# A change to a kernel

A Trainium2 kernel in Tile. Each change is traced through the code before it is run; then its result is given, and at the end why.

## The inputs

From the reference program:

~~~python
D_MODEL = 1024
BATCH = 1
SEQ = 512
DEPTH = 2
CONV_WIDTH = 512
CONV_GROUPS = 8
CONV_K = 3
MLA_HEADS = 8
MLA_Q_LORA = 256
MLA_KV_LORA = 128
MLA_NOPE = 64
MLA_ROPE = 32
MLA_V = 64
MLA_QK = MLA_NOPE + MLA_ROPE
ROPE_THETA = 10000.0
DIL_PATTERNS = ((128, 1), (512, 4), (2048, 16))
DIL_GROUPS = len(DIL_PATTERNS)
DIL_HEADS = 8
DIL_HEAD_DIM = 64
DIL_WIDTH = DIL_HEADS * DIL_HEAD_DIM
N_BRANCH = 3
Q_BLOCK = 128
EPS = 1e-6
SPLIT_SIZES = ((CONV_WIDTH,) * 4
               + (MLA_Q_LORA, MLA_KV_LORA, MLA_ROPE, MLA_HEADS * MLA_V)
               + (DIL_GROUPS * DIL_WIDTH,) * 3 + (DIL_WIDTH,)
               + (N_BRANCH * D_MODEL,))
SPLIT_POINTS = tuple(int(v) for v in np.cumsum(SPLIT_SIZES)[:-1])
N_IN = int(sum(SPLIT_SIZES))
kernel_name = 'hybrid_gatedconv_mla_dilated_layer'
_drawn_inputs = setup_inputs
def setup_inputs(seed: int = 0) -> dict:
    key = jax.random.key(seed)
    ks = jax.random.split(key, 18)
    f32 = jnp.float32
    def nrm(k, shape, scale):
        return jax.random.normal(k, shape, f32) * scale
    def gain(k, shape):
        return 1.0 + 0.02 * jax.random.normal(k, shape, f32)
    Ld = DEPTH
    return {
        'x': jax.random.normal(ks[0], (BATCH, SEQ, D_MODEL), f32),
        'norm_g': gain(ks[1], (Ld, D_MODEL)),
        'w_in': nrm(ks[2], (Ld, D_MODEL, N_IN), D_MODEL ** -0.5),
        'b_gate': nrm(ks[3], (Ld, N_BRANCH * D_MODEL), 0.1),
        'conv_w': nrm(ks[4], (Ld, CONV_K, CONV_WIDTH), CONV_K ** -0.5),
        'conv_b': nrm(ks[5], (Ld, CONV_WIDTH), 0.02),
        'q_a_norm_g': gain(ks[6], (Ld, MLA_Q_LORA)),
        'w_uq': nrm(ks[7], (Ld, MLA_Q_LORA, MLA_HEADS * MLA_QK), MLA_Q_LORA ** -0.5),
        'kv_a_norm_g': gain(ks[8], (Ld, MLA_KV_LORA)),
        'w_ukv': nrm(ks[9], (Ld, MLA_KV_LORA, MLA_HEADS * (MLA_NOPE + MLA_V)), MLA_KV_LORA ** -0.5),
        'mla_q_norm_g': gain(ks[10], (Ld, MLA_QK)),
        'mla_k_norm_g': gain(ks[11], (Ld, MLA_QK)),
        'dil_q_norm_g': gain(ks[12], (Ld, DIL_GROUPS, DIL_HEAD_DIM)),
        'dil_k_norm_g': gain(ks[13], (Ld, DIL_GROUPS, DIL_HEAD_DIM)),
        'w_out_a': nrm(ks[14], (Ld, CONV_WIDTH, D_MODEL), CONV_WIDTH ** -0.5),
        'w_out_b': nrm(ks[15], (Ld, MLA_HEADS * MLA_V, D_MODEL), (MLA_HEADS * MLA_V) ** -0.5),
        'w_out_c': nrm(ks[16], (Ld, DIL_WIDTH, D_MODEL), DIL_WIDTH ** -0.5),
        'w_o': nrm(ks[17], (Ld, D_MODEL, D_MODEL), D_MODEL ** -0.5),
    }
def setup_inputs(seed=0):
    import zlib
    import numpy as np
    out = dict(_drawn_inputs(seed))
    spreads = {}
    factors = {'norm_g': 2.786,
     'b_gate': 3.067,
     'conv_b': 5.87,
     'q_a_norm_g': 8.0,
     'kv_a_norm_g': 8.0,
     'mla_q_norm_g': 8.0,
     'mla_k_norm_g': 8.0,
     'dil_q_norm_g': 8.0,
     'dil_k_norm_g': 8.0}
    for name, (base, spread) in spreads.items():
        noise = np.random.default_rng([zlib.crc32(name.encode()), seed]).standard_normal(out[name].shape)
        drawn = base * np.exp(spread * noise) if base else spread * noise
        out[name] = jnp.asarray(drawn.astype(out[name].dtype))
    for name, factor in factors.items():
        out[name] = (out[name] * factor).astype(out[name].dtype)
    return out
~~~

## The kernel

This version passes the check below. Parts that the changes do not touch are left out, as marked.

~~~python
from contextlib import ExitStack
from itertools import chain
import concourse.bass as bass
import concourse.tile as tile
from concourse import mybir
from concourse._compat import with_exitstack
F32 = mybir.dt.float32
F32R = mybir.dt.float32r
I32 = mybir.dt.int32
AF = mybir.ActivationFunctionType
ALU = mybir.AluOpType
AX = mybir.AxisListType
P = 128
S = 512
D = 1024
KD = D // P
NCH = S // P
DEPTH = 2
N_IN = 11168
EPS = 1e-6
MLA_SCALE = 96 ** -0.5
FAR = 1e30
HIGHEST = 3e38
W_AHEAD = 250
C8, C2, W_RAW, W_BUF = 2, 39, 5, 5
F_LORA, F_P1, F_P2, F_MLA, F_TAIL, N_TAIL = 27, 6, 15, 1.5, 5.0, 28
NV_POOL, N_WAKE = 1, 11
LAG, PV_LAG, T_LAG, T_GAP = 2, 2, 15, 4
P1_AT, P2_AT = (0, 8, 16), (6, 14, 22)
L_STEPS = ((5, 7, 8), (2, 4, 8))
DIL_A, DIL_GAP, DIL_B, DIL_C = 8, 32, 3, 2
A_AFTER = (3, 4, 6, 7)
C_AB, C_AC, C_AX, C_AZ = 0, 512, 1024, 1536
C_LORA, W_LORA = 2048, 416
C_BZ, C_DIL, C_CZ, C_GATE = 2464, 2976, 7584, 8096
O_NORM, O_BG, O_CW, O_CB = 0, 8, 32, 44
O_QA, O_KVA, O_MQ, O_MK, O_DQ, O_DK, N_PRM = 48, 50, 51, 52, 53, 56, 59
@with_exitstack
def hybrid_kernel(ctx: ExitStack, tc: tile.TileContext, a: dict):
    nc = tc.nc
    cp = ctx.enter_context(tc.tile_pool(name="cp", bufs=1))
    hp = ctx.enter_context(tc.tile_pool(name="hp", bufs=1))
    wp = ctx.enter_context(tc.tile_pool(name="wp", bufs=4))
    sp = ctx.enter_context(tc.tile_pool(name="sp", bufs=2))
    dp = ctx.enter_context(tc.tile_pool(name="dp", bufs=2, space=bass.MemoryType.DRAM))
    pp = ctx.enter_context(tc.tile_pool(name="pp", bufs=2, space=bass.MemoryType.PSUM))
    ctx.enter_context(tc.manual_schedule(engines={mybir.EngineType.PE}))
    uid = [0]
    wlast = [None]
    def nm(s):
        uid[0] += 1
        return f"{s}_{uid[0]}"
    def psum(tag):
        return pp.tile([P, 512], F32, tag=tag, name=nm(tag), bufs=1 if tag in ("pv", "p1") else 2)
    def t8(shape, dt=F32):
        return sp.tile(shape, dt, tag="c8", name=nm("c8"), bufs=C8)
    def t2(shape, dt=F32):
        return sp.tile(shape, dt, tag="c2", name=nm("c2"), bufs=C2)
    def small(shape, tag, bufs=2):
        return sp.tile(shape, F32, tag=tag, name=nm(tag), bufs=bufs)
    ident = cp.tile([P, P], F32, name="ident")
    mask = cp.tile([P, S], F32, name="mask")
    cos2 = cp.tile([P, NCH, 32], F32, name="cos2")
    sin2 = cp.tile([P, NCH, 32], F32, name="sin2")
    ones = cp.tile([P, 1], F32, name="ones")
    nc.vector.memset(ones, 1.0)
    def load_constants():
        nc.sync.dma_start(ident, a["ident"])
        nc.sync.dma_start(mask, a["mask"])
        nc.sync.dma_start(cos2, a["cos2"])
        nc.sync.dma_start(sin2, a["sin2"])
    hhi = hp.tile([P, KD, S], F32R, name="hhi")
    hlo = hp.tile([P, KD, S], F32R, name="hlo")
    def rsqrt(y, v, shape):
        sh = sp.tile(shape, I32, tag="rs_i", name=nm("rs_i"), bufs=3)
        t = sp.tile(shape, F32, tag="rs_t", name=nm("rs_t"), bufs=3)
        nc.vector.tensor_scalar(out=sh, in0=v.bitcast(I32), scalar1=1, scalar2=None, op0=ALU.logical_shift_right)
        nc.vector.tensor_scalar(out=y.bitcast(I32), in0=sh, scalar1=-1, scalar2=0x5F3759DF, op0=ALU.mult, op1=ALU.add)
        for _ in range(3):
            nc.vector.scalar_tensor_tensor(out=t, in0=y, scalar=-0.5, in1=v, op0=ALU.mult, op1=ALU.mult)
            nc.vector.tensor_tensor(out=t, in0=t, in1=y, op=ALU.mult)
            nc.vector.scalar_tensor_tensor(out=y, in0=t, scalar=1.5, in1=y, op0=ALU.add, op1=ALU.mult)
    def split_weights(n, dmas, parts=1):
        with tc.high_priority(offset=max(0, min(W_AHEAD, tc.cur_priority - base[0]))):
            raw = wp.tile([P, 1024], F32, tag="wraw", name=nm("wraw"), bufs=W_RAW)
            for lo_, hi_, view, src in dmas:
                wlast[0] = nc.sync.dma_start(view(raw[:, lo_:hi_]), src)
            hi = wp.tile([P, 1024], F32R, tag="whi", name=nm("whi"), bufs=W_BUF)
            lo = wp.tile([P, 1024], F32R, tag="wlo", name=nm("wlo"), bufs=W_BUF)
            for i in range(parts):
                c = slice(i * n // parts, (i + 1) * n // parts)
                nc.scalar.copy(hi[:, c], raw[:, c])
                nc.vector.tensor_sub(lo[:, c], raw[:, c], hi[:, c])
        return hi, lo
    def mm3(out, lhs, rhs, start, stop):
        nc.tensor.matmul(out, lhs[0], rhs[0], start=start, stop=False)
        nc.tensor.matmul(out, lhs[0], rhs[1], start=False, stop=False)
        nc.tensor.matmul(out, lhs[1], rhs[0], start=False, stop=stop)
    def after_weights(dma):
        tc.add_manual_dep(dma.ins, wlast[0].ins.name,
                          mybir.DependencyInfo(mybir.DependencyClass.NoSync, mybir.DependencyReason.DATA),
                          reason="not before it is needed")
    def proj_t(wsrc, box, X=None):
        hi, lo = split_weights(1024, [(0, 1024, lambda t: t.rearrange("p (k n) -> p k n", k=KD), wsrc)])
        ps = psum("pj")
        for k in range(KD):
            cs = slice(k * P, (k + 1) * P)
            rhs = (X["hi"][k], X["lo"][k]) if X else (hhi[:, k], hlo[:, k])
            mm3(ps, (hi[:, cs], lo[:, cs]), rhs, k == 0, k == KD - 1)
            yield
        box.append(ps)
    def proj_n(wq, width, evac):
        for c in range(NCH):
            ps = psum("pj")
            for k in range(KD):
                hi, lo = wq[k // 2]
                cs = slice((k % 2) * width, (k % 2 + 1) * width)
                mm3(ps[:, :width], (of_class(hhi[:, k], c), of_class(hlo[:, k], c)), (hi[:, cs], lo[:, cs]), k == 0, k == KD - 1)
                if k == KD - 1:
                    evac(c, ps)
                yield
    def drain(g):
        for _ in g:
            pass
    def advance(g, n):
        for _ in range(n):
            if next(g, "end") == "end":
                return
    def tok_nat(c):
        return slice(c * P, (c + 1) * P)
    def to_chunks(t, r):
        return t.rearrange("p (c x) -> p x c", c=NCH)[:, 32 * r:32 * r + 32]
    def of_class(t, r):
        return t[:, r * P:(r + 1) * P]
    def split_to(hi, lo, src):
        nc.scalar.copy(hi, src)
        nc.vector.tensor_sub(lo, src, hi)
    x_dram = a["xT"].rearrange("(k p) t -> p k t", p=P)
    out_dram = a["out"].rearrange("(k p) t -> p k t", p=P)
    x_src = x_dram
    def load_params(l, later=False):
        prm = small([P, N_PRM], "prm")
        ropeg = small([P, 2, 32], "ropeg")
        for dma in (nc.sync.dma_start(prm, a["prm"][l]), nc.sync.dma_start(ropeg, a["ropeg"][l])):
            if later:
                after_weights(dma)
        return prm, ropeg
    def new_x():
        return {"x": [], "hi": [], "lo": [], "acc": small([P, S], "acc", 1)}
    def take_chunk(X, k, prm):
        src = X["x"][k]
        hi, lo = t2([P, S], F32R), t2([P, S], F32R)
        X["hi"].append(hi)
        X["lo"].append(lo)
        g = prm[:, O_NORM + k:O_NORM + k + 1]
        if k == 0:
            nc.scalar.activation(X["acc"], src, AF.Square)
        else:
            sq = t2([P, S])
            nc.scalar.activation(sq, src, AF.Square)
            nc.vector.tensor_add(X["acc"], X["acc"], sq)
        nc.scalar.activation(hi, src, AF.Copy, scale=g)
        nc.vector.scalar_tensor_tensor(out=lo, in0=src, scalar=g, in1=hi, op0=ALU.mult, op1=ALU.subtract)
    wake = t2([P, P])
    nc.gpsimd.memset(wake, 1.0)
    ps = psum("tr")
    for _ in range(N_WAKE):
        nc.tensor.matmul(ps[:, :P], wake, wake, start=True, stop=True)
    X = new_x()
    base = [1 << 40]
    for l in range(DEPTH):
        w_in = a["w_in"][l].rearrange("(k p) n -> p k n", p=P)
        last = l == DEPTH - 1
        lat = t8([P, NCH, W_LORA])
        pl = [psum("sc"), psum("sc"), psum("pv"), psum("p1")]
        wl = {}
        def lora_w(k):
            n = W_LORA
            dmas = [(0, 2 * n, lambda t: t.rearrange("p (k n) -> p k n", k=2), w_in[:, k:k + 2, C_LORA:C_LORA + n])]
            wl[k // 2] = split_weights(2 * n, dmas)
        def lora(k0, k1):
            for k in range(k0, k1):
                if k // 2 not in wl:
                    lora_w(k)
                hi, lo = wl[k // 2]
                cs = slice((k % 2) * W_LORA, (k % 2 + 1) * W_LORA)
                for c in range(NCH):
                    mm3(pl[c][:, :W_LORA], (of_class(X["hi"][k], c), of_class(X["lo"][k], c)),
                        (hi[:, cs], lo[:, cs]), k == 0, k == KD - 1)
        def row_scale():
            psv = psum("tr")
            for c in range(NCH):
                nc.tensor.matmul(psv[:, c:c + 1], of_class(X["acc"], c), ones, start=True, stop=True)
            v = small([P, NCH], "nv")
            r = small([P, NCH], "nr")
            nc.vector.tensor_scalar(out=v, in0=psv[:, :NCH], scalar1=1.0 / D, scalar2=EPS, op0=ALU.mult, op1=ALU.add)
            rsqrt(r, v, [P, NCH])
            return r
        n0, n1, n2 = L_STEPS[l]
        if l == 0:
            with tc.manual_schedule(engines={mybir.EngineType.Activation, mybir.EngineType.DVE, mybir.EngineType.SP}):
                n = W_LORA
                raw = wp.tile([P, 1024], F32, tag="wraw", name=nm("wraw"), bufs=W_RAW)
                halves = [slice(i * n, (i + 1) * n) for i in range(2)]
                nc.sync.dma_start(raw[:, halves[0]], w_in[:, 0, C_LORA:C_LORA + n])
                X["x"].append(t2([P, S]))
                nc.sync.dma_start(X["x"][0], x_dram[:, 0])
                prm = small([P, N_PRM], "prm")
                nc.sync.dma_start(prm, a["prm"][0])
                nc.sync.dma_start(raw[:, halves[1]], w_in[:, 1, C_LORA:C_LORA + n])
                x0 = X["x"][0]
                g0 = prm[:, O_NORM:O_NORM + 1]
                X["hi"].append(t2([P, S], F32R))
                X["lo"].append(t2([P, S], F32R))
                nc.scalar.activation(X["hi"][0], x0, AF.Copy, scale=g0)
                nc.vector.scalar_tensor_tensor(out=X["lo"][0], in0=x0, scalar=g0, in1=X["hi"][0],
                                               op0=ALU.mult, op1=ALU.subtract)
                whi = wp.tile([P, 1024], F32R, tag="whi", name=nm("whi"), bufs=W_BUF)
                wlo = wp.tile([P, 1024], F32R, tag="wlo", name=nm("wlo"), bufs=W_BUF)
                for c in halves:
                    split_to(whi[:, c], wlo[:, c], raw[:, c])
                wl[0] = whi, wlo
                nc.scalar.activation(X["acc"], x0, AF.Square)
                for k in range(1, KD):
                    for i in (k,) if k < 6 else (6, 7) if k == 6 else ():
                        X["x"].append(t2([P, S]))
                        nc.sync.dma_start(X["x"][i], x_dram[:, i])
                    if k == 2:
                        ropeg = small([P, 2, 32], "ropeg")
                        nc.sync.dma_start(ropeg, a["ropeg"][0])
                    take_chunk(X, k, prm)
                    if k % 2 == 0:
                        lora_w(k)
                load_constants()
                lora(0, n0)
                r = row_scale()
        else:
            lora(0, n0)
            r = row_scale()
        lora(n0, n1)
        psr = psum("tr")
        for c in range(NCH):
            nc.tensor.matmul(of_class(psr, c), r[:, c:c + 1].to_broadcast([P, P]), ident, start=True, stop=True)
        for k in range(KD):
            h32 = t2([P, S])
            nc.vector.scalar_tensor_tensor(out=h32, in0=X["x"][k], scalar=prm[:, O_NORM + k:O_NORM + k + 1],
                                           in1=psr, op0=ALU.mult, op1=ALU.mult)
            nc.scalar.copy(hhi[:, k], h32)
            nc.vector.tensor_sub(hlo[:, k], h32, hhi[:, k])
        lora(n1, n2)
        if l == 0:
            base[0] = tc.cur_priority
            psr_sb = t2([P, S])
            nc.scalar.copy(psr_sb, psr)
        prm2 = small([P, 24 + 4], "prm2")
        nc.vector.tensor_scalar(out=prm2[:, 0:24], in0=prm[:, O_BG:O_BG + 24], scalar1=0.5, scalar2=None, op0=ALU.mult)
        nc.vector.tensor_scalar(out=prm2[:, 24:27], in0=prm[:, O_DQ:O_DQ + 3], scalar1=-0.125, scalar2=None, op0=ALU.mult)
        nc.vector.tensor_scalar(out=prm2[:, 27:28], in0=prm[:, O_MQ:O_MQ + 1], scalar1=-MLA_SCALE, scalar2=None, op0=ALU.mult)
        rt = small([P, 2, 2, NCH, 32], "rt", 1)
        for i in range(2):
            g = ropeg[:, i].unsqueeze(1).to_broadcast([P, NCH, 32])
            nc.vector.tensor_tensor(out=rt[:, i, 0], in0=cos2, in1=g, op=ALU.mult)
            nc.vector.tensor_tensor(out=rt[:, i, 1], in0=sin2, in1=g, op=ALU.mult)
        ss = small([P, 12], "lss")
        junk = t2([P, S])
        for c in range(NCH):
            nc.scalar.activation(lat[:, c], pl[c][:, :W_LORA], AF.Copy, scale=r[:, c:c + 1])
            for i, (b, e) in enumerate(((0, 256), (256, 384))):
                nc.scalar.activation(junk[:, b:e], lat[:, c, b:e], AF.Square, accum_out=ss[:, 4 * i + c:4 * i + c + 1])
        kraw = small([P, NCH, 32], "kraw", 1)
        kscr = dp.tile([S, 32], F32, tag="kscr", name=nm("kscr"))
        nc.sync.dma_start(kscr.rearrange("(r p) d -> p r d", p=P), lat[:, :, 384:416])
        nc.sync.dma_start(kraw, kscr.rearrange("(p c) d -> p c d", p=P))
        for c in range(NCH):
            nc.scalar.activation(junk[:, 0:32], kraw[:, c], AF.Square, accum_out=ss[:, 8 + c:9 + c])
        lv = small([P, 8], "lv")
        lr = small([P, 8], "lr")
        nc.vector.tensor_scalar(out=lv[:, 0:4], in0=ss[:, 0:4], scalar1=1.0 / 256, scalar2=EPS, op0=ALU.mult, op1=ALU.add)
        nc.vector.tensor_scalar(out=lv[:, 4:8], in0=ss[:, 4:8], scalar1=1.0 / 128, scalar2=EPS, op0=ALU.mult, op1=ALU.add)
        rsqrt(lr, lv, [P, 8])
        for c in range(NCH):
            nc.vector.tensor_scalar(out=lat[:, c, 0:256], in0=lat[:, c, 0:256], scalar1=lr[:, c:c + 1], scalar2=None, op0=ALU.mult)
            nc.vector.tensor_scalar(out=lat[:, c, 256:384], in0=lat[:, c, 256:384], scalar1=lr[:, 4 + c:5 + c], scalar2=None, op0=ALU.mult)
        def rope(dst, src, which, shape):
            ta = rt[:, which, 0]
            tb = rt[:, which, 1]
            if len(shape) == 4:
                ta = ta.unsqueeze(2).to_broadcast(shape)
                tb = tb.unsqueeze(2).to_broadcast(shape)
            tt = t2([P, 2] + shape[1:])
            t0, t1 = tt[:, 0], tt[:, 1]
            nc.vector.tensor_tensor(out=t0, in0=src, in1=ta, op=ALU.mult)
            nc.vector.tensor_tensor(out=t1, in0=src, in1=tb, op=ALU.mult)
            nc.vector.tensor_add(dst[..., 0:16], t0[..., 0:16], t1[..., 16:32])
            nc.vector.tensor_add(dst[..., 16:32], t0[..., 16:32], t1[..., 0:16])
        kpe = small([P, NCH, 32], "kpe", 1)
        rope(kpe, kraw, 1, [P, NCH, 32])
        cqh, cql = [], []
        def lora_t():
            for f in range(3):
                ps = psum("tr")
                for c in range(NCH):
                    nc.tensor.transpose(to_chunks(ps, c), lat[:, c, f * P:(f + 1) * P], ident)
                hi, lo = t2([P, S], F32R), t2([P, S], F32R)
                cqh.append(hi)
                cql.append(lo)
                g = prm[:, O_QA + f:O_QA + f + 1]
                nc.scalar.activation(hi, ps, AF.Copy, scale=g)
                nc.vector.scalar_tensor_tensor(out=lo, in0=ps, scalar=g, in1=hi, op0=ALU.mult, op1=ALU.subtract)
                yield
        half_y = {}
        def gate_y(y, which, f, zs):
            if (which, f) not in half_y:
                half_y[which, f] = zs
                return
            zs = half_y[which, f] if zs is None else zs
            nc.vector.scalar_tensor_tensor(out=y[f], in0=y[f], scalar=0.5, in1=zs, op0=ALU.mult, op1=ALU.mult)
        ob = {}
        w_uq = a["w_uq"][l].rearrange("(k p) n -> p k n", p=P)
        w_ukv = a["w_ukv"][l]
        mla = {}
        def mla_prep_w(p):
            o = 0 if p % 2 else 768
            dmas = [(o, o + 256, lambda t: t, w_ukv[:, p * 256:(p + 1) * 256])]
            if p % 2 == 0:
                dmas.insert(0, (0, 768, lambda t: t.rearrange("p (k n) -> p k n", k=2),
                                w_uq[:, :, p * 192:(p + 2) * 192]))
            mla[p] = {"w": split_weights(o + 256, dmas)}
        def mla_p1(p):
            m = mla[p]
            hi, lo = m["w"]
            even = p % 2 == 0
            if even:
                m["q"] = t8([P, NCH, 384])
                m["rq"] = small([P, 24], "s24c")
                s2 = small([P, 24], "s24a")
                v2 = small([P, 24], "s24b")
                r2 = m["rq"]
            else:
                m["q"], m["rq"] = mla[p - 1]["q"], mla[p - 1]["rq"]
                s2 = small([P, 24], "s24a")
                v2 = small([P, 24], "s24b")
# ... lines 343 to 346 left out
            for c in range(NCH):
                tk = tok_nat(c)
                if even:
                    ps = psum("p1")
                    for k in range(2):
                        cs = slice(k * 384, (k + 1) * 384)
                        mm3(ps[:, :384], (cqh[k][:, tk], cql[k][:, tk]), (hi[:, cs], lo[:, cs]), k == 0, k == 1)
                    nc.scalar.copy(natq[:, c], ps[:, :384])
                    sq = t2([P, 384])
                    nc.scalar.activation(sq, natq[:, c], AF.Square)
                    nc.vector.reduce_sum(s2[:, 4 * c:4 * c + 4], sq.rearrange("p (h d) -> p h d", h=4), axis=AX.X)
                    yield
                ps = psum("p1")
                mm3(ps[:, :256], (cqh[2][:, tk], cql[2][:, tk]), (hi[:, o:o + 256], lo[:, o:o + 256]), True, True)
                nc.scalar.copy(m["kv"][c // 2][:, c % 2], ps[:, :256])
                if c < NCH - 1:
                    yield
            halves = [t.rearrange("p c (h d) -> p c h d", h=2) for t in m["kv"]]
            sk = t2([P, NCH, 2, 64])
            for i in range(2):
                nc.scalar.activation(sk[:, 2 * i:2 * i + 2], halves[i][:, :, :, 0:64], AF.Square)
            nc.vector.reduce_sum(s2[:, 16:24], sk.rearrange("p c h d -> p (c h) d"), axis=AX.X)
            kv_ = s2[:, 16:24].rearrange("p (c h) -> p c h", h=2)
            nc.vector.tensor_tensor(out=kv_, in0=kv_, in1=ss[:, 8:12].unsqueeze(2).to_broadcast([P, NCH, 2]), op=ALU.add)
            f = slice(0 if even else 16, 24)
            nc.vector.tensor_scalar(out=v2[:, f], in0=s2[:, f], scalar1=1.0 / 96, scalar2=EPS, op0=ALU.mult, op1=ALU.add)
            rsqrt(r2[:, f], v2[:, f], [P, 24 - f.start])
            hq = slice(2 * (p % 2), 2 * (p % 2) + 2)
            nq = natq.rearrange("p c (h d) -> p c h d", h=4)[:, :, hq]
            rope(nq[:, :, :, 64:96], nq[:, :, :, 64:96], 0, [P, NCH, 2, 32])
            rq = m["rq"][:, 0:16].rearrange("p (c h) -> p c h", h=4)[:, :, hq].unsqueeze(3)
            nc.vector.tensor_tensor(out=nq, in0=nq, in1=rq.to_broadcast([P, NCH, 2, 96]), op=ALU.mult)
            vhl = []
            for i in range(2):
                vt = t2([P, 2, 2, P], F32R)
                v_ = halves[i][:, :, :, 64:128]
                nc.scalar.copy(vt[:, :, :, 0:64], v_)
                nc.gpsimd.tensor_sub(vt[:, :, :, 64:128], v_, vt[:, :, :, 0:64])
                vhl += [vt[:, 0], vt[:, 1]]
# ... lines 386 to 388 left out
                nc.vector.tensor_tensor(out=halves[i][:, :, :, 64:96],
                                        in0=kpe[:, 2 * i:2 * i + 2].unsqueeze(2).to_broadcast([P, 2, 2, 32]),
                                        in1=rk.to_broadcast([P, 2, 2, 32]), op=ALU.mult)
            m.update(vhl=vhl, qk=[])
            yield
        def mla_p2(p):
            m = mla[p]
            for h in range(2):
                qk = []
                m["qk"].append(qk)
                for i in range(2):
                    ps = psum("p1" if i else "tr")
                    for c in range(NCH):
                        o = (2 * (p % 2) + h) * 96
                        src = m["kv"][c // 2][:, c % 2, h * P:h * P + 96] if i else m["q"][:, c, o:o + 96]
                        nc.tensor.transpose(ps[:96, tok_nat(c)], src, ident)
                    g = prm[:96, O_MK:O_MK + 1] if i else prm2[:96, 27:28]
                    hi, lo = t2([P, S], F32R), t2([P, S], F32R)
                    qk += [hi, lo]
# ... lines 408 to 413 left out
        def mla_scores(n):
# ... lines 415 to 421 left out
            st = small([P, 4], "mst", 6)
            nc.vector.tensor_tensor_reduce(pr[:, :n_], ps[:, :n_], mask[:, S - n_:], op0=ALU.add, op1=ALU.min,
                                           scale=1.0, scalar=HIGHEST, accum_out=st[:, 0:1])
            nc.scalar.activation(pr[:, :n_], pr[:, :n_], AF.Exp, bias=st[:, 0:1], scale=-1.0, accum_out=st[:, 2:3])
            nc.vector.reciprocal(st[:, 3:4], st[:, 2:3])
            nc.gpsimd.tensor_scalar(out=pr[:, :n_], in0=pr[:, :n_], scalar1=st[:, 3:4], scalar2=1.0, op0=ALU.mult, op1=ALU.mult)
            mp[n] = pr
        def mla_trans(n):
# ... lines 430 to 438 left out
            for j in range(0, c + 1, 2):
                e = min(2, c + 1 - j)
                src = pst[:, j * P:(j + e) * P].rearrange("p (j q) -> p j q", q=P)
                split_to(pt[0][j // 2][:, 0:e, qs], pt[1][j // 2][:, 0:e, qs], src)
        def mla_pv(i):
# ... lines 444 to 456 left out
            tmp = t2([P, 256])
            nc.scalar.copy(tmp[own], po[oth, 0:256])
            if p not in ob:
                ob[p] = t2([P, S])
# ... lines 461 to 465 left out
        def mla_main():
            prep = iter(())
            def more():
                if next(prep, "end") is None:
                    yield False
            for n in range(32 + LAG + PV_LAG + 1):
                for p in range(1, 4):
                    if n == P1_AT[p - 1]:
                        drain(prep)
                        mla_prep_w(p)
                        prep = mla_p1(p)
                    if n == P2_AT[p - 1]:
                        drain(prep)
                        prep = mla_p2(p)
                if n < 32:
                    mla_scores(n)
                    yield n >= N_TAIL
                yield from more()
                if 0 <= n - LAG < 32:
                    mla_trans(n - LAG)
                    yield n >= N_TAIL
                yield from more()
                i = n - LAG - PV_LAG
                if 0 <= i < 32 and i % 2 == 1:
# ... lines 490 to 494 left out
        def dil_unit(u):
            p, g = u // 3, u % 3
            m = dil.setdefault(p, {"qkt": [], "v": [None] * 3, "nat": [None] * 3})
            if m["nat"][g] is None:
                m["nat"][g] = sp.tile([P, NCH, 256], F32, tag="c4", name=nm("c4"), bufs=3)
            return m, p, g
        def dil_block(b):
            u0 = b // 3 * 4
            pieces = [(u0 + i // 3, i % 3) for i in range(b % 3 * 4, b % 3 * 4 + 4)]
            for u, s in pieces:
                m, p, g = dil_unit(u)
                if s == 2:
                    m["v"][g] = t2([P, NCH, P])
                    if g == 0:
                        m["bias"] = sp.tile([P, 2, S], F32, tag="bias", name=nm("bias"), bufs=1)
                        after_weights(nc.sync.dma_start(m["bias"], a["bias"][2 * p:2 * p + 2].rearrange("h p n -> p h n")))
            runs = []
            for i, (u, s) in enumerate(pieces):
                if runs and runs[-1][1] == u:
                    runs[-1][3] += 1
                else:
                    runs.append([i, u, s, 1])
            wq = []
            for q in range(4):
                dmas = []
                for i, u, s, n in runs:
                    c0 = u % 3 * 512 + u // 3 * P
                    if n == 1:
                        dmas.append((0, 1024, lambda t, i=i: t.rearrange("p (k n) -> p k n", k=2)[:, :, i * P:i * P + P],
                                     w_dil[:, 2 * q:2 * q + 2, s, c0:c0 + P]))
                        continue
                    for k in range(2):
                        o = k * 512 + i * P
                        dmas.append((o, o + n * P, lambda t, n=n: t.rearrange("p (s n) -> p s n", s=n),
                                     w_dil[:, 2 * q + k, s:s + n, c0:c0 + P]))
                wq.append(split_weights(1024, dmas))
            def evac(c, ps):
                for i, u, s, n in runs:
                    m, p, g = dil_unit(u)
                    nqk = min(n, 2 - s) if s < 2 else 0
                    if nqk:
                        nc.scalar.copy(m["nat"][g][:, c, s * P:(s + nqk) * P], ps[:, i * P:(i + nqk) * P])
                    if nqk < n:
                        nc.scalar.copy(m["v"][g][:, c], ps[:, (i + nqk) * P:(i + n) * P])
            yield from proj_n(wq, 512, evac)
            for u, s in pieces:
                if s == 2 and u % 3 == 0:
                    vt = dil[u // 3]["v"][0]
                    vscr = dp.tile([S, P], F32, tag="vscr", name=nm("vscr"))
                    nc.sync.dma_start(vscr.rearrange("(r p) d -> p r d", p=P), vt)
                    nc.sync.dma_start(vt, vscr.rearrange("(p c) d -> p c d", p=P))
                if s == 1:
                    dil_norm(u)
        def dil_norm(u):
# ... lines 549 to 553 left out
            for c in (0, 2):
                sq = t2([P, 2, 256])
                nc.scalar.activation(sq, nat[:, c:c + 2], AF.Square)
                nc.vector.reduce_sum(s2[:, 4 * c:4 * c + 8], sq.rearrange("p c (h d) -> p (c h) d", d=64), axis=AX.X)
            nc.vector.tensor_scalar(out=v2, in0=s2, scalar1=1.0 / 64, scalar2=EPS, op0=ALU.mult, op1=ALU.add)
            rsqrt(r2, v2, [P, 16])
# ... lines 560 to 564 left out
        def dil_t(p, g):
# ... lines 566 to 568 left out
            for i in range(2):
                ps = psum("p1" if i else "tr")
                for c in range(NCH):
                    dst = to_chunks(ps, c) if g == 0 else ps[:, tok_nat(c)]
                    nc.tensor.transpose(dst, nat[:, c, i * P:(i + 1) * P], ident)
                gg = prm2[:, 24 + g:25 + g] if i == 0 else prm[:, O_DK + g:O_DK + g + 1]
                if g == 0:
                    st = [t2([P, S], F32R) for _ in range(2)]
# ... lines 577 to 593 left out
        def dil_scores(p):
# ... lines 595 to 599 left out
            for g, c0, c1 in ((0, 0, 2), (0, 2, 4), (1, 0, 4), (2, 0, 4)):
# ... lines 601 to 632 left out
                for dst, src, b, mc, _ in blocks:
                    nc.vector.tensor_tensor_reduce(dst, src, b, op0=ALU.add, op1=ALU.min,
                                                   scale=1.0, scalar=HIGHEST, accum_out=mc)
                for dst, _, _, mc, sc_ in blocks:
                    nc.scalar.activation(dst, dst, AF.Exp, bias=mc, scale=-1.0, accum_out=sc_)
                for h in range(2):
                    m["pr"][h].append(pcs[h])
                yield
        def dil_weights(p):
            m = dil[p]
            e0, e12 = m["e0"], m["e12"]
            scr = dp.tile([S, 8], F32, tag="scr", name=nm("scr"))
            nc.sync.dma_start(scr.rearrange("(r p) v -> p r v", p=P), e12.rearrange("p r g h v -> p r (g h v)"))
            en = small([P, NCH, 2, 2, 2], "en")
            nc.sync.dma_start(en.rearrange("p c g h v -> p (c g h v)"), scr.rearrange("(p c) v -> p (c v)", p=P))
            mm = small([P, NCH, 2], "jm")
            nc.vector.tensor_tensor(out=mm, in0=e0[:, :, :, 0], in1=en[:, :, 0, :, 0], op=ALU.min)
            nc.vector.tensor_tensor(out=mm, in0=mm, in1=en[:, :, 1, :, 0], op=ALU.min)
            wt = small([P, 3, NCH, 2], "jw")
            for g in range(3):
# ... lines 653 to 668 left out
            scr2 = dp.tile([S, 4], F32, tag="scr2", name=nm("scr2"))
            nc.sync.dma_start(scr2.rearrange("(p c) v -> p (c v)", p=P), w12.rearrange("p c g h -> p (c g h)"))
            nc.sync.dma_start(w12p.rearrange("p r g h -> p r (g h)"), scr2.rearrange("(r p) v -> p r v", p=P))
            m["pt"] = []
            m["w"] = w0, w12p
        def dil_scale(p, h):
            m = dil[p]
            w0, w12p = m["w"]
            pr = m["pr"][h]
            for c in range(NCH):
                o = (c % 2) * 256 + (0 if c else P)
                pb = pr[c // 2][:, o:(c % 2) * 256 + 256]
                nc.vector.tensor_scalar(out=pb, in0=pb, scalar1=w0[:, c, h:h + 1], scalar2=None, op0=ALU.mult)
            for g in range(2):
                for c in range(NCH):
                    pb = pr[2 + g][:, tok_nat(c)]
                    nc.vector.tensor_scalar(out=pb, in0=pb, scalar1=w12p[:, c, g, h:h + 1], scalar2=None, op0=ALU.mult)
        def dil_trans(p, h):
# ... lines 687 to 707 left out
            pt.append(t2([P, S]))
            nc.scalar.copy(pt[-1], pst)
            pt.append(p2)
            yield
        def dil_pv(p):
# ... lines 713 to 716 left out
            for g in range(3):
# ... lines 718 to 722 left out
                            out = po[hs[h]].rearrange("d (a c) -> d c a", c=NCH)[:, c:c + n // P]
                            rhs = pt[c // 2][:, (c % 2) * 256:(c % 2) * 256 + n]
                        else:
                            out, rhs = of_class(po[hs[h]], c), pt[1 + g][:, tok_nat(c)]
                        nc.tensor.matmul(out, vs[g][:, c, hs[h]], rhs, start=(g == 0 and c == 0),
                                         stop=(g == 2 and c == 3), skip_group_check=True)
                if g == 2:
                    oc[p] = t2([P, S])
                    nc.scalar.copy(oc[p], po)
                    gate_y(oc, "c", p, None)
                yield
        def dil_main(p):
            for _ in dil_scores(p):
                yield DIL_A
            dil_weights(p)
            yield DIL_GAP
            for h in range(2):
                dil_scale(p, h)
            for h in range(2):
                for _ in dil_trans(p, h):
                    yield DIL_B
            for _ in dil_pv(p):
                yield DIL_C
        def silu2(ps):
            th = t2([P, S])
            nc.scalar.activation(th, ps, AF.Tanh, scale=0.5)
            nc.vector.scalar_tensor_tensor(out=th, in0=th, scalar=1.0, in1=ps, op0=ALU.add, op1=ALU.mult)
            return th
        def z_tile(col, src, which, f):
            box = []
            yield from proj_t(w_in[:, :, col + f * P:col + (f + 1) * P], box)
            zs = silu2(box[0])
            gate_y(src, which, f, zs)
        ya = {}
        def conv_tile(f):
            def proj(col, X=None):
                box.clear()
                yield from proj_t(w_in[:, :, col + f * P:col + (f + 1) * P], box, X)
            def cw(tap):
                return prm[:, O_CW + tap * 4 + f:O_CW + tap * 4 + f + 1]
            box = []
            ac = t2([P, S])
            cv = ya[f] = t2([P, S])
            raw_x = l == 0 and f == 0
            yield from proj(C_AC, X if raw_x else None)
            if raw_x:
                nc.vector.tensor_mul(ac, box[0], psr_sb)
            else:
                nc.scalar.copy(ac, box[0])
            yield from proj(C_AX)
            nc.vector.tensor_mul(ac, box[0], ac)
            nc.vector.tensor_scalar(out=cv, in0=ac, scalar1=cw(2), scalar2=prm[:, O_CB + f:O_CB + f + 1],
                                    op0=ALU.mult, op1=ALU.add)
            cv4, ac4 = (t.rearrange("p (r x) -> p r x", r=4) for t in (cv, ac))
            for d in (1, 2):
                runs = [(cv[:, d * P:S], ac[:, 0:S - d * P])]
                for to, frm, n in ((32, 0, 96), (4, 96, 28), (1, 124, 3)):
                    runs.append((cv4[:, 0:d, to:to + n], ac4[:, 4 - d:4, frm:frm + n]))
                for dst, src in runs:
                    nc.vector.scalar_tensor_tensor(out=dst, in0=src, scalar=cw(2 - d), in1=dst, op0=ALU.mult, op1=ALU.add)
            yield from proj(C_AB)
            nc.vector.tensor_mul(cv, box[0], cv)
            yield from proj(C_AZ)
            zs = silu2(box[0])
            nc.vector.scalar_tensor_tensor(out=cv, in0=cv, scalar=0.5, in1=zs, op0=ALU.mult, op1=ALU.mult)
        ys = {}
        branch_y = (ya, ob, oc)
        w_outs = [a[n][l].rearrange("(k p) n -> p k n", p=P) for n in ("w_out_a", "w_out_b", "w_out_c")]
        merged = []
        def split_y(i, fs):
            for f in fs:
                hl = ys[i, f] = t2([P, S], F32R), t2([P, S], F32R)
                split_to(hl[0], hl[1], branch_y[i][f])
        mg = []
        def gate_pair(i, d2):
            if i == 0 and d2 % 2 == 0:
                mg.append(t8([P, 4, S]))
            ths = []
            for e in range(2):
                dt = 2 * d2 + e
                box = []
                for n, _ in enumerate(proj_t(w_in[:, :, C_GATE + i * D + dt * P:C_GATE + i * D + (dt + 1) * P], box)):
                    if d2 == 0 and n % 4 == 1:
                        split_y(i, (2 * e + n // 4,))
                    yield
                th = t2([P, S])
                nc.scalar.activation(th, box[0], AF.Tanh, scale=0.5, bias=prm2[:, i * 8 + dt:i * 8 + dt + 1])
                ths.append(th)
            hi, lo = split_weights(1024, [(0, 1024, lambda t: t.rearrange("p (k n) -> p k n", k=4),
                                           w_outs[i][:, :, d2 * 256:(d2 + 1) * 256])])
            for e in range(2):
                dt = 2 * d2 + e
                ps = psum("pj")
                for k in range(4):
                    cs = slice(k * 256 + e * P, k * 256 + e * P + P)
                    mm3(ps, (hi[:, cs], lo[:, cs]), ys[i, k], k == 0, k == 3)
                    yield
                acc = mg[dt // 4][:, dt % 4]
                nc.vector.scalar_tensor_tensor(out=ths[e] if i else acc, in0=ths[e], scalar=1.0, in1=ps, op0=ALU.add, op1=ALU.mult)
                if i:
                    nc.vector.tensor_add(acc, acc, ths[e])
                if i == 2:
                    hl = t2([P, S], F32R), t2([P, S], F32R)
                    split_to(hl[0], hl[1], acc)
                    merged.append(hl)
        def with_transposes(gen, units):
            for _ in range(T_LAG if units else 0):
                next(gen)
                yield
            for u in units:
                for _ in dil_t(u // 3, u % 3):
                    yield
                    for _ in range(T_GAP):
                        next(gen)
                        yield
                if u % 3 == 2:
                    ready[0] = u // 3
            yield from gen
        def filler():
            for f in range(3):
                yield from conv_tile(f)
            for f in range(4):
                yield from z_tile(C_BZ, ob, "b", f)
            yield from conv_tile(3)
            prev = []
            for b in range(9):
                yield from with_transposes(dil_block(b), prev)
                prev = [b // 3 * 4 + i for i in ((0,), (1, 2), (3,))[b % 3]]
                if b in A_AFTER:
                    yield from gate_pair(0, A_AFTER.index(b))
            yield from with_transposes(chain(*(gate_pair(1, d2) for d2 in range(4))), prev)
            for f in range(4):
                yield from z_tile(C_CZ, oc, "c", f)
            for d2 in range(4):
                yield from gate_pair(2, d2)
        ready = [-1]
        fill = filler()
        advance(fill, F_LORA)
        for _ in lora_t():
            advance(fill, 2)
        mla_prep_w(0)
        advance(fill, F_P1)
        for _ in mla_p1(0):
            advance(fill, 2)
        advance(fill, F_P2)
        for _ in mla_p2(0):
            advance(fill, 2)
        due = 0.0
        for tail in mla_main():
            due += F_TAIL if tail else F_MLA
            while due >= 1:
                due -= 1
                advance(fill, 1)
        for p in range(4):
            while ready[0] < p:
                advance(fill, 1)
            for n in dil_main(p):
                advance(fill, n)
        drain(fill)
        w_o = a["w_o"][l].rearrange("(k p) n -> p k n", p=P)
        if not last:
            prm, ropeg = load_params(l + 1, later=True)
            X = new_x()
            x_next = dp.tile([D, S], F32, tag="xnext", name="xnext", bufs=1).rearrange("(k p) t -> p k t", p=P)
        for dt in range(KD):
            hi, lo = split_weights(1024, [(0, 1024, lambda t: t.rearrange("p (k n) -> p k n", k=KD),
                                           w_o[:, :, dt * P:(dt + 1) * P])])
            xr = small([P, S], "xr")
            after_weights(nc.sync.dma_start(xr, x_src[:, dt]))
            ps = psum("pj")
            for k in range(KD):
                cs = slice(k * P, (k + 1) * P)
                mm3(ps, (hi[:, cs], lo[:, cs]), merged[k], k == 0, k == KD - 1)
            xo = t2([P, S])
            if not last:
                X["x"].append(xo)
            parts = 2 if last and dt == KD - 1 else 1
            for i in range(parts):
                c = slice(i * S // parts, (i + 1) * S // parts)
                nc.vector.scalar_tensor_tensor(out=xo[:, c], in0=ps[:, c], scalar=0.5, in1=xr[:, c], op0=ALU.mult, op1=ALU.add)
                if last:
                    (nc.scalar if i else nc.sync).dma_start(out_dram[:, dt, c], xo[:, c])
            if not last:
                nc.sync.dma_start(x_next[:, dt], xo)
                take_chunk(X, dt, prm)
        if not last:
            x_src = x_next
def _reorder(t):
    return t.reshape(4, 8, 4, 4, -1).transpose(3, 2, 1, 0, 4).reshape(t.shape)
def _restore(t):
    return t.reshape(4, 4, 8, 4, -1).transpose(3, 2, 1, 0, 4).reshape(t.shape)
# ... lines 914 to 921 left out
    def chunks(t):
        return np.ascontiguousarray(t[tok].reshape(P, NCH, 32))
# ... lines 924 to 928 left out
    bias = np.empty((8, P, 512), f)
# ... lines 930 to 936 left out
def _layout(inputs):
    import numpy as np
    g = {k: np.asarray(v) for k, v in inputs.items()}
    def cols(t):
        return t.reshape(DEPTH, -1, P).transpose(0, 2, 1)
    ones32 = np.ones((DEPTH, 32), np.float32)
    zeros32 = np.zeros((DEPTH, 32), np.float32)
    def gain96(t):
        return np.concatenate([t[:, :64], ones32, zeros32], 1)[:, :, None]
    def gain64(t):
        return np.concatenate([t, t], 2).transpose(0, 2, 1)
    prm = np.concatenate([
        cols(g["norm_g"]), cols(g["b_gate"]), cols(g["conv_w"]), cols(g["conv_b"]), cols(g["q_a_norm_g"]),
        cols(g["kv_a_norm_g"]), gain96(g["mla_q_norm_g"]), gain96(g["mla_k_norm_g"]),
        gain64(g["dil_q_norm_g"]), gain64(g["dil_k_norm_g"])], 2)
    ropeg = np.stack([g["mla_q_norm_g"][:, 64:], g["mla_k_norm_g"][:, 64:]], 1)
    ropeg = np.broadcast_to(ropeg[:, None], (DEPTH, P, 2, 32))
    arrays = {"xT": _reorder(g["x"][0]).T, "prm": prm, "ropeg": ropeg}
    for n in ("w_in", "w_uq", "w_ukv", "w_out_a", "w_out_b", "w_out_c", "w_o"):
        arrays[n] = g[n]
    arrays.update(_constants())
    return {k: np.ascontiguousarray(v) for k, v in arrays.items()}
def kernel(**inputs):
    import numpy as np
    import concourse.bacc as bacc
    from concourse.bass_utils import run_bass_kernel_spmd
    arrays = _layout(inputs)
    nc = bacc.Bacc("TRN2", target_bir_lowering=False, num_devices=1, dynamic_dma_scratch_size=1024)
    aps = {k: nc.dram_tensor(k, v.shape, mybir.dt.from_np(v.dtype), kind="ExternalInput").ap()
           for k, v in arrays.items()}
    aps["out"] = nc.dram_tensor("out", (D, S), F32, kind="ExternalOutput").ap()
    with tile.TileContext(nc) as tc:
        hybrid_kernel(tc, aps)
    r = run_bass_kernel_spmd(nc, [arrays], core_ids=[0])
    return np.ascontiguousarray(_restore(r.results[0]["out"].T))[None]
~~~

## The check

Each version is built for the chip and then run in the instruction-level simulator with its race detector on. The run must end, and the outputs must be finite and agree with the reference within bounds. A version can fail by a data race, a semaphore race, a deadlock, NaN or inf, wrong values, a read of memory that it has not written, or a refusal by the build. The simulator fills memory that was never written with NaN and refuses most reads of bytes that still belong to an earlier tile. Tile gives a tile its slot at its first write; tiles of one tag take their slots in the order in which the code first writes them, while other ready work may be reordered; a deadlock over slots is found when the kernel is built. The race detector takes semaphore waits and drains, with what follows from them, as order. Queue order serves between TensorE's matmuls and transposes, except in the row-tile case below; on another engine it does not order a compute instruction's write after an earlier compute instruction's read, whatever the distance. It also counts as data races, when nothing orders them, two engines on one PSUM bank and 32-partition quadrant, reads included; two matmuls from different row tiles of one tiling mode into one bank and quadrant; and two Pool instructions in which different Q7 cores both read or both write the same 16 partitions, the cores being counted from each operand's start partition. A wait on an engine's compute instruction covers its earlier compute instructions. Most reads of SBUF or PSUM bytes last written under another tensor's name are refused, padding included.

## Change 1, to the kernel above

~~~diff
--- before.py
+++ after.py
@@ -29,7 +29,7 @@
 P1_AT, P2_AT = (0, 8, 16), (6, 14, 22)
 L_STEPS = ((5, 7, 8), (2, 4, 8))
 DIL_A, DIL_GAP, DIL_B, DIL_C = 8, 32, 3, 2
-A_AFTER = (3, 4, 6, 7)
+CONV_AFTER = (4, 6, 7)
 C_AB, C_AC, C_AX, C_AZ = 0, 512, 1024, 1536
 C_LORA, W_LORA = 2048, 416
 C_BZ, C_DIL, C_CZ, C_GATE = 2464, 2976, 7584, 8096
@@ -839,18 +839,16 @@
                     ready[0] = u // 3
             yield from gen
         def filler():
-            for f in range(3):
-                yield from conv_tile(f)
+            yield from conv_tile(0)
             for f in range(4):
                 yield from z_tile(C_BZ, ob, "b", f)
-            yield from conv_tile(3)
             prev = []
             for b in range(9):
                 yield from with_transposes(dil_block(b), prev)
                 prev = [b // 3 * 4 + i for i in ((0,), (1, 2), (3,))[b % 3]]
-                if b in A_AFTER:
-                    yield from gate_pair(0, A_AFTER.index(b))
-            yield from with_transposes(chain(*(gate_pair(1, d2) for d2 in range(4))), prev)
+                if b in CONV_AFTER:
+                    yield from conv_tile(1 + CONV_AFTER.index(b))
+            yield from with_transposes(chain(*(gate_pair(i, d2) for i in range(2) for d2 in range(4))), prev)
             for f in range(4):
                 yield from z_tile(C_CZ, oc, "c", f)
             for d2 in range(4):
~~~

### Trace

1. The diff, in its order.
- Constants: `A_AFTER = (3, 4, 6, 7)` goes and `CONV_AFTER = (4, 6, 7)` comes.
- `filler`, head: `conv_tile(0)` stays first, the four `C_BZ` `z_tile`s follow, then the blocks. Tag c2 (`ya`, `zs`) and PSUM tag pj are touched.
- `filler`, loop: `conv_tile(1..3)` run after blocks 4, 6, 7. The four `gate_pair(0, ·)` move to the last `with_transposes`, ahead of `gate_pair(1, ·)`. Tags c2, c8 and the weight tags are touched.

2. Names and indices. `CONV_AFTER.index(b)` gives 0, 1, 2, so tiles 1, 2, 3 are built. `split_y(0, ...)` in `gate_pair(0, 0)` reads `ya[0..3]`, all written by block 7's conv. `raw_x` needs only f = 0, still first, with `psr_sb` written earlier. No unwritten read appears here.

3. Does the wrapped generator run out? `with_transposes` takes 15 steps and then 4 after each `dil_t` yield. A block has 32 steps, as before; the final chain now has 8 × 24 = 192. It cannot run dry sooner than the old 96.

4. Does the filler reach `split_y(2, ...)` before `oc` exists? After the last units there remain about 192 − 23 + 32 steps before `gate_pair(2, 0)`, against 96 − 23 + 32 formerly. The margin grows. `gate_y` takes either order of `zs` and `ob`. Closed.

5. PSUM and weights: every projection still uses pj with two buffers, and each moved producer is evacuated before its box is dropped. `mg` (c8) is first written later than before, after the MLA q tiles are done. No new operand kind is introduced.

6. How early do the dilated units now come? Before `mla_main`, the filler advances 27 + 6 + 6 + 16 (eight yields of `mla_p1(0)`) + 15, then about 8 in `mla_p2(0)`: about 78. Formerly the blocks began at step 160 (four convs of 32 and four z of 8). Now they begin at 32 + 32 = 64. With two yields per `dil_t` (left out, assumed from its two passes), block 0 ends at 96, block 1 at 130, block 2 at 166, block 3 at 200.

7. Position in MLA. Each main yield before n = 28 advances 1.5. By n = 22 there are about 22 score, 20 transpose, 24 prep and 9 pv yields, near 75, so the filler stands around 190. Formerly that was still block 0. Now units 0, 1 and 2 are transposed and unit 3 is under way.

8. What do those units hold? `m["v"][g] = t2(...)` is one c2 slot per unit. `m["qkt"]` lasts until `dil_scores`; q and k in high and low halves suggest four c2 slots per unit, though those lines of `dil_t` are left out. Three units make about 15 slots, with part of unit 3 beyond. Their last readers are in `dil_main`, which the code emits only after the `mla_main` loop ends.

9. What does MLA need from the same 39 slots near n = 22? `P2_AT` puts pair 3's eight q/k tiles beside head 1 of pair 2 (four): 12. `vhl` of two pairs is 4, kv about 2, `pr` in flight about 3, `pt` about 4, `ob` and the waiting `zs` about 5. That is about 30, some of it inferred because the allocation lines are omitted. Old total: 30 plus four `ya` and one `v`, about 35, which fits. New total: 30 plus one `ya` plus 15 to 19, about 46 to 50, over `C2=39`.

10. Can waiting resolve it? PE is under `manual_schedule`, so its order is the code's. An MLA tile's first write waits for a c2 slot; the dilated tiles holding slots are freed by score and pv matmuls that stand later in PE's queue, behind MLA matmuls that need the waiting tile. First writes of one tag also keep code order, so later tiles cannot slip past. That is a closed cycle, found in the build.

11. Does the change lower pressure elsewhere enough? The eight `ys[0, ·]` tiles leave the blocks' span, but they were first written after block 3, around the end of MLA, and `ya` gives back only three slots in the span concerned. It does not cover the 15 or more added.

12. Weighing: names, PSUM and generator lengths close. The c2 excess during MLA is the leading fault, counted partly through omitted lines. Forecast: a slot deadlock over tag c2 at build.

Verdict before the run: it deadlocks (chance of passing: 17 in 100).

### Result

The version deadlocked.

~~~text
DeadlockException: Deadlock detected!
Tile bias_348_1653 (needed by I-1654, InstDMACopy from kernel.py::510) is waiting for a slot of tag 'bias' of pool 'sp' (bufs=1); all of that tag's slots are held by bias_158_847.
Tile whi_350_1659 (needed by I-1661, InstTensorCopy from kernel.py::92) is waiting for a slot of tag 'whi' of pool 'wp' (bufs=5); all of that tag's slots are held by whi_244_1214, whi_247_1223, whi_250_1232, whi_253_1241, whi_290_1416.
Tile wraw_457_2114 (needed by I-2115, InstDMACopy from kernel.py::87) is waiting for a slot of tag 'wraw' of pool 'wp' (bufs=5); all of that tag's slots are held by wraw_349_1655, wraw_352_1663, wraw_355_1671, wraw_358_1679, wraw_428_2025.
Tile c2_299_1437 (needed by I-1486, InstTensorCopy from kernel.py::361) is waiting for a slot of tag 'c2' of pool 'sp' (bufs=39); all of that tag's slots are held by c2_100_556, c2_101_557, c2_103_571, c2_104_572, c2_106_586, c2_107_587, c2_124_652, c2_135_718, c2_148_789, c2_149_794, c2_150_808, c2_155_842, c2_157_846, c2_209_1066, c2_210_1071, c2_241_1207, c2_259_1271, c2_264_1297, c2_265_1298, c2_266_1304, c2_267_1305, c2_271_1325, c2_272_1326, c2_274_1336, c2_277_1353, c2_278_1354, c2_281_1376, c2_282_1377, c2_284_1385, c2_285_1386, c2_293_1424, c2_304_1458, c2_305_1459, c2_306_1460, c2_30 [cut]
Tile p1_316_1506 (needed by I-1507, InstMatmult from kernel.py::96) is waiting for a slot of tag 'p1' of pool 'pp' (bufs=1); all of that tag's slots are held by p1_312_1482.
If the tiles on a line above must be live at the same time, raise bufs= for their tag or give some of them another tag.
  line 966, in kernel: with tile.TileContext(nc) as tc:
~~~

## Trying a fix

Steps 10 and 12 found it: `c2_299_1437`, the kv copy at line 361, waits while all `C2=39` slots are held (list cut). `bias_348` follows soon in block 2, so the stall likely comes earlier, in pair 2's `mla_p1`. Repair: slow the filler to offset 96 removed steps.

~~~diff
--- before.py
+++ after.py
@@ -24,5 +24,5 @@
 W_AHEAD = 250
 C8, C2, W_RAW, W_BUF = 2, 39, 5, 5
-F_LORA, F_P1, F_P2, F_MLA, F_TAIL, N_TAIL = 27, 6, 15, 1.5, 5.0, 28
+F_LORA, F_P1, F_P2, F_MLA, F_TAIL, N_TAIL = 27, 6, 15, 0.4, 3.0, 28
 NV_POOL, N_WAKE = 1, 11
 LAG, PV_LAG, T_LAG, T_GAP = 2, 2, 15, 4
~~~

From step 78, about 97 yields at 0.4 reach about 117 by n = 28, so unit 0 is transposed near yield 82, about where the old order did it at 1.5, and with three fewer `ya` tiles. The slower tail keeps blocks from outrunning `dil_main`. The risk is later: `gate_pair(0, 0)` now meets unit 11 while the four `ob` tiles still wait, about four c2 slots more than before. Yield counts rest partly on omitted lines. Chance of passing: 73 in 100.

The patched version passed the check.

The patched version passed in the simulator and was not run on a chip. The patch cures the fault: it emits fewer filler steps between MLA yields, which gives up overlap there, and leaves change 1 intact. `F_MLA` and `F_TAIL` were changed together, so neither value is proven alone. "96 removed steps" is wrong: the three convs were moved behind blocks 4, 6 and 7. The yield counts rest partly on left-out lines.

## Why change 1 failed

All 39 slots are taken when the kv copy, which has to empty the one p1 buffer, asks for one. The next p1 matmul stops, and PE runs in code order, so nothing behind it can free a c2 slot.

The `v` tiles of units 0 and 1 and unit 0's transposed q/k wait for `dil_main`, after `mla_main`. The same 39 slots also hold `cqh`/`cql`: the first four tiles are needed until pair 2's `mla_p1`, the last two until pair 3's.

Before the change, four convs and four `z_tile`s put 160 filler steps ahead of block 0. At 1.5 steps per yield, unit 0 was transposed only near the end of MLA. The change left 64 steps and kept the rate.

The deciding rule, a fixed number of slots with first writes in code order under an in-order PE, comes from the code, the check and the message.

On a chip. The build stops while the instructions are being ordered, so no program exists and nothing reaches a chip.

The trace in hindsight. Steps 6 and 10 decided it: blocks at 64 instead of 160, and a c2 wait closed through PE order.

Step 7, "units 0, 1 and 2 are transposed and unit 3 is under way", counts at n = 22 and does not describe the stop: block 1's four whi tiles are still held, so no unit beyond unit 0 can have been transposed. The one whi tile held after them fits pair 2's weights, prepared at n = 8, not "near n = 22".

Step 11, "the 15 or more added", does not hold at the stop, where the dilated tiles are two `v` tiles plus unit 0's q/k tiles. Step 9 leaves out the six `cqh`/`cql` slots, all of which count at n = 8.

Steps 8 and 9 rested on left-out lines. The result settles the c2 doubt, and the patched version, which keeps the new order and only slows the filler, bears out that the pace made the excess.

To carry over. When filler work is moved earlier under an in-order PE, count the shared tag's live tiles from the first point where the moved work meets the main loop, including operands still awaited by later phases. Check whether their releasing matmuls stand behind the blocked one.
